# A change to a kernel

A Trainium2 kernel in Tile for eight cores. Each change is traced through the code before it is run; then its result is given, and at the end why.

## The inputs

From the reference program:

~~~python
D_MODEL = 2048
BATCH = 1
SEQ = 256
DEPTH = 1
HEAD_DIM = 64
SCALE = HEAD_DIM ** -0.5
Q_BLOCK = 128
NORM_EPS = 1e-6
NEG = -1e30
TINY = 1e-30
DIL_GROUPS = ((128, 1), (512, 4), (2048, 16))
N_DIL_GROUPS = 3
A_HEADS = 8
A_WIDTH = A_HEADS * HEAD_DIM
B_HEADS = 16
B_KV_GROUPS = 2
B_HEADS_PER_GROUP = B_HEADS // B_KV_GROUPS
CMP_LEN = 32
CMP_STRIDE = 16
CMP_HIDDEN = 256
SEL_LEN = 64
SEL_TOPK = 16
SEL_LOCAL = 2
FORCED_SCORE = 1e6
WIN = 512
B_WIDTH = B_HEADS * HEAD_DIM
C_HEADS = 8
C_VDIM = 2 * HEAD_DIM
C_WIDTH = C_HEADS * C_VDIM
N_BUCKETS = 32
BIAS_MAX_DIST = 2048
N_BIAS_A = N_DIL_GROUPS * A_HEADS
N_BIAS_HEADS = N_BIAS_A + B_HEADS + C_HEADS
D_FF = 4 * D_MODEL
N_BRANCHES = 3
IN_SPLITS = (
    3 * N_DIL_GROUPS * A_HEADS * HEAD_DIM,
    B_HEADS * HEAD_DIM,
    6 * B_KV_GROUPS * HEAD_DIM,
    3 * B_HEADS,
    C_HEADS * 2 * HEAD_DIM,
    C_HEADS * 2 * HEAD_DIM,
    C_HEADS * C_VDIM,
    N_BRANCHES * D_MODEL,
)
IN_COLS = sum(IN_SPLITS)
def setup_float32(seed: int = 0) -> dict:
    key = jax.random.key(0)
    ks = jax.random.split(key, 24)
    f32 = jnp.float32
    L = DEPTH
    def w(k, shape, fan_in):
        return jax.random.normal(k, shape, f32) * fan_in ** -0.5
    def gain(k, shape):
        return 1.0 + 0.02 * jax.random.normal(k, shape, f32)
    return {
        "x": jax.random.normal(ks[0], (BATCH, SEQ, D_MODEL), f32),
        "rel_bias": 0.2 * jax.random.normal(ks[1], (N_BUCKETS, N_BIAS_HEADS), f32),
        "w_in": w(ks[2], (L, D_MODEL, IN_COLS), D_MODEL),
        "cmp_k_pos": 0.2 * jax.random.normal(ks[3], (L, CMP_LEN, HEAD_DIM), f32),
        "cmp_v_pos": 0.2 * jax.random.normal(ks[4], (L, CMP_LEN, HEAD_DIM), f32),
        "cmp_k_w1": w(ks[5], (L, CMP_LEN * HEAD_DIM, CMP_HIDDEN), CMP_LEN * HEAD_DIM),
        "cmp_k_w2": w(ks[6], (L, CMP_HIDDEN, HEAD_DIM), CMP_HIDDEN),
        "cmp_v_w1": w(ks[7], (L, CMP_LEN * HEAD_DIM, CMP_HIDDEN), CMP_LEN * HEAD_DIM),
        "cmp_v_w2": w(ks[8], (L, CMP_HIDDEN, HEAD_DIM), CMP_HIDDEN),
        "diff_lambda": 0.1 * jax.random.normal(ks[9], (L, 4, HEAD_DIM), f32),
        "diff_norm": gain(ks[10], (L, C_VDIM)),
        "w_branch_a": w(ks[11], (L, A_WIDTH, D_MODEL), A_WIDTH),
        "w_branch_b": w(ks[12], (L, B_WIDTH, D_MODEL), B_WIDTH),
        "w_branch_c": w(ks[13], (L, C_WIDTH, D_MODEL), C_WIDTH),
        "w_out": w(ks[14], (L, D_MODEL, D_MODEL), D_MODEL),
        "norm_mix_pre": gain(ks[15], (L, D_MODEL)),
        "norm_mix_post": gain(ks[16], (L, D_MODEL)),
        "norm_mlp_pre": gain(ks[17], (L, D_MODEL)),
        "norm_mlp_post": gain(ks[18], (L, D_MODEL)),
        "w_up": w(ks[19], (L, D_MODEL, D_FF), D_MODEL),
        "w_down": w(ks[20], (L, D_FF, D_MODEL), D_FF),
    }
def setup_float32(seed=0):
    import zlib
    import numpy as np
    out = dict(_drawn_inputs(seed))
    spreads = {}
    factors = {'cmp_k_pos': 78.403,
     'diff_lambda': 3.712,
     'diff_norm': 3.6,
     'norm_mix_post': 10.626,
     'norm_mlp_pre': 36.152,
     'norm_mlp_post': 60.346,
     'cmp_v_pos': 2.842}
    for name, (base, spread) in spreads.items():
        noise = np.random.default_rng([zlib.crc32(name.encode()), seed]).standard_normal(out[name].shape)
        drawn = base * np.exp(spread * noise) if base else spread * noise
        out[name] = jnp.asarray(drawn.astype(out[name].dtype))
    for name, factor in factors.items():
        out[name] = (out[name] * factor).astype(out[name].dtype)
    return out
def setup_inputs():
    return {k: jnp.asarray(v).astype(jnp.bfloat16) for k, v in setup_float32(0).items()}
~~~

## The kernel

This version passes the check below. Parts that the changes do not touch are left out, as marked.

~~~python
import math
import numpy as np
from concourse import mybir
import concourse.bass as bass
AF = mybir.ActivationFunctionType
OP = mybir.AluOpType
AX = mybir.AxisListType
BF = mybir.dt.bfloat16
F32 = mybir.dt.float32
MESH = ("core_a", "core_b", "hbm")
GROUPS = [list(range(8))]
NEG = -1e30
EPS = 1e-6
TINY = 1e-30
def input_shard_spec():
    return {
        "cmp_k_w1": (None, None, MESH),
        "cmp_v_w1": (None, None, MESH),
        "w_branch_a": (None, None, MESH),
# ... lines 20 to 25 left out
def _bf(a):
    import ml_dtypes
    return np.ascontiguousarray(a).astype(ml_dtypes.bfloat16)
def _bucket(d):
    d = np.asarray(d)
    logd = np.log(np.maximum(d, 1).astype(np.float32) / np.float32(16))
    far = 16 + (logd / np.float32(math.log(2048 / 16)) * np.float32(16)).astype(np.int32)
    return np.where(d < 16, d, np.minimum(far, 31))
def _constants():
    ident = np.eye(128, dtype=np.float32)
    anti = ident[::-1].copy()
    shift8 = np.zeros((128, 64), np.float32)
    shift8[np.arange(64) + 64, np.arange(64)] = 8.0
    ones = np.full((128, 128), 1.0 / 128, np.float32)
    t = np.arange(256).reshape(2, 128)
    ok = (16 * np.arange(15)[None, None, :] + 31) <= t[:, :, None]
    cneg = np.zeros((2, 128, 16), np.float32)
    c01 = np.zeros((2, 128, 16), np.float32)
# ... lines 44 to 50 stand in the diff
    oh = np.zeros((36, 384), np.float32)
    b = _bucket(np.maximum(dist, 0))
    oh[b, np.arange(384)] = (dist >= 0).astype(np.float32)
    oh[32] = np.where((dist < 0) | (dist > 128), NEG, 0.0)
    oh[33] = np.where((dist < 0) | (dist % 4 != 0), NEG, 0.0)
    oh[34] = np.where((dist < 0) | (dist % 16 != 0), NEG, 0.0)
    oh[35] = np.where(dist < 0, NEG, 0.0)
    kind = np.zeros((36, 6), np.float32)
    kind[32, 0] = kind[33, 1] = kind[34, 2] = 1.0
    kind[35, 3:] = 1.0
    oh = np.concatenate([oh, kind], axis=1)
    p = np.arange(128)
    mask16 = (p[:, None] % 16 == p[None, :] % 16).astype(np.float32) / 2048.0
    return _bf(consts), _bf(oh), mask16
def kernel(tc, ins, outs):
# ... lines 66 to 68 left out
    w_in = ins["w_in"][0].rearrange("(k p) n -> p k n", p=128)
    x = ins["x"][0]
    rel = ins["rel_bias"]
# ... lines 72 to 74 left out
    mask_d = nc.inline_tensor(mask_np, name="cst_mask")
    V, S, T, G = nc.vector, nc.scalar, nc.tensor, nc.gpsimd
    es = ExitStack()
    with es:
        es.enter_context(tc.manual_schedule())
        wp = es.enter_context(tc.sbuf_pool(name="weights", bufs=1))
        sp = es.enter_context(tc.sbuf_pool(name="small", bufs=1))
        work = es.enter_context(tc.sbuf_pool(name="work", bufs=2))
        dp = es.enter_context(tc.tile_pool(name="dram", bufs=1, space=bass.MemoryType.DRAM))
        ps = es.enter_context(tc.psum_pool(name="psum", bufs=1))
        xt = [wp.tile([128, 2048], BF, name=f"xt{a}", tag=f"x{a}") for a in range(2)]
# ... lines 86 to 92 stand in the diff
        cneg = cst[:, 448:480].rearrange("p (q n) -> p q n", q=2)
        c01 = cst[:, 480:512].rearrange("p (q n) -> p q n", q=2)
        gp16 = sp.tile([16, 128], BF, name="gp16")
        S.dma_start(out=gp16[:], in_=ins["norm_mix_pre"][0].rearrange("(k p) -> k p", p=128))
        oh = sp.tile([36, 390], BF, name="oh")
        G.dma_start(out=oh[:], in_=oh_d[:])
# ... lines 99 to 101 left out
        G.dma_start(out=sm[32:33], in_=ins["diff_norm"][0].unsqueeze(0))
        for ty, nm in enumerate(("cmp_k_pos", "cmp_v_pos")):
            G.dma_start(out=sm[16 * ty:16 + 16 * ty], in_=ins[nm][0].rearrange("(j l) d -> j (l d)", l=2))
        lamv = sp.tile([128, 4, 64], BF, name="lamv")
        G.dma_start(out=lamv[:], in_=ins["diff_lambda"][0].partition_broadcast(128))
        w2k = sp.tile([128, 2, 2, 64], BF, name="w2k")
        w2v = sp.tile([128, 2, 64], BF, name="w2v")
        def rank16(t_, q, n, per):
            return bass.AP(t_.tensor, t_.offset + q * 16 * n, [[per * n, 8], [n, 16], [1, n]])
        def w2_loads():
            for q in range(2):
                for dup in range(2):
                    G.dma_start(out=w2k[:, q, dup], in_=rank16(ins["cmp_k_w2"][0], q, 64, 32))
                G.dma_start(out=w2v[:, q], in_=rank16(ins["cmp_v_w2"][0], q, 64, 32))
        junk = [wp.tile([128, 2, 1024], BF, name=f"junk{a}", tag=f"g{a}") for a in range(2)]
        kv_s = sp.tile([128, 2, 102], BF, name="kv_s")
# ... lines 118 to 123 stand in the diff
        oc_r = wp.tile([128, 8, 256], BF, name="oc_r")
        ob_s = sp.tile([128, 256], BF, name="ob_s")
        ob_r = wp.tile([128, 8, 256], BF, name="ob_r")
        sem_of = {}
        def open_cc(recvs):
            c_ = ExitStack()
            h_ = c_.enter_context(tc.collective(replica_groups=GROUPS, shared_outs=[r[:] for r in recvs], sems=len(recvs)))
            sem_of.update({id(r): (h_, s_) for r, s_ in zip(recvs, h_.sems)})
            return c_
        def xchg(dst, dst_ap, src_ap, **kw):
# ... lines 134 to 140 stand in the diff
            return [ps.tile([128, 512], F32, name=f"{name}{t}", tag=f"S{t}", bufs=2) for t in range(2)]
        wz = sp.tile([128, 512], BF, name="wz")
        V.memset(wz[:], 0.0)
        def keep_warm(n, tag="pp"):
            d_ = ps.tile([128, 512], F32, name="warmp", tag=tag, bufs=3 if tag == "pp" else None)
            for _ in range(n):
                T.matmul(d_[:], wz[:, 0:128], wz[:], start=True, stop=True)
        nhalf = sp.tile([128, 2], F32, name="nhalf")
        G.memset(nhalf[:], -0.5)
        onesf = sp.tile([128, 128], F32, name="onesf")
        G.memset(onesf[:], 1.0)
        vpad = sp.tile([128, 2, 2, 192], BF, name="vpad")
        G.memset(vpad[:], 0.0)
# ... lines 154 to 160 stand in the diff
        V.memset(epsv[:], EPS)
        warm = sp.tile([128, 1], F32, name="warm")
# ... lines 163 to 168 stand in the diff
        def norm_sq(a):
            if a == 0:
                S.activation(junk[a][:, 0], xt[a][:, 0:1024], AF.Square, accum_out=ss[:, a, 0:1])
                V.scalar_tensor_tensor(junk[a][:, 1], xt[a][:, 1024:2048], 1.0, xt[a][:, 1024:2048], OP.mult, OP.mult, accum_out=ss[:, a, 1:2])
                V.tensor_tensor(ss[:, a, 0:1], ss[:, a, 0:1], ss[:, a, 1:2], OP.add)
            else:
                S.activation(junk[a][:].rearrange("p u n -> p (u n)"), xt[a][:], AF.Square, accum_out=ss[:, a, 0:1])
            S.activation(rstd[:, a:a + 1], ss[:, a, 0:1], AF.Sqrt, scale=1.0 / 2048, bias=epsv[:])
        def norm_diag(a):
            V.reciprocal(rstd[:, a:a + 1], rstd[:, a:a + 1])
            V.tensor_scalar(diag[:, a], ident, rstd[:, a:a + 1], None, OP.mult)
        hT = wp.tile([128, 16, 256], BF, name="hT")
        gpre = sp.tile([128, 16], F32, name="gpre")
        def xpose(a, k4, on_v):
            pt = ps.tile([128, 512], F32, name="xT", tag=("S0", "S1")[k4 % 2], bufs=2)
            for k in range(4):
                T.matmul(pt[:, k * 128:k * 128 + 128], xt[a][:, (k4 * 4 + k) * 128:(k4 * 4 + k) * 128 + 128], diag[:, a], start=(k == 0), stop=(k == 3), skip_group_check=True)
            if on_v:
                V.tensor_tensor(hT[:, k4 * 4:k4 * 4 + 4, a * 128:a * 128 + 128], pt[:].rearrange("p (k t) -> p k t", k=4),
                                gpre[:, k4 * 4:k4 * 4 + 4].unsqueeze(2).to_broadcast([128, 4, 128]), OP.mult)
            else:
                for k in range(4):
                    S.activation(hT[:, k4 * 4 + k, a * 128:a * 128 + 128], pt[:, k * 128:k * 128 + 128], AF.Copy, scale=gpre[:, k4 * 4 + k:k4 * 4 + k + 1])
# ... lines 192 to 194 left out
        gpp = pp("gpp")
        T.matmul(gpp[:, 0:16], gp16[:], ident[0:16, 0:16], start=True, stop=True)
# ... lines 197 to 204 left out
        def hold(i, after):
            holds.append((i, after))
        def load(out_, in_, nbytes, run):
            d = nc.sync.dma_start(out=out_, in_=in_)
            per = run / 330.0 * (2 if run < 512 else 1)
            stream.append((d, nbytes / run * max(per, 0.44)))
            return d
        def wcols(off, n):
            return w_in[:, :, bass.ds(off, n)] if not isinstance(off, int) else w_in[:, :, off:off + n]
        A0, BQ, BKV = 0, 4608, 5632
        CQ, CK, CV, MG = 6448, 7472, 8496, 9520
# ... lines 216 to 223 stand in the diff
        def load128(dst, off):
            for kk in range(2):
                load(dst[:, kk * 8:kk * 8 + 8], wcols(pid * 128 + off, 128)[:, kk * 8:kk * 8 + 8], 1 << 18, 256)
        load128(w_qk[3], CQ)
        load128(w_qk[4], CK)
        for ty, nm in enumerate(("cmp_k_w1", "cmp_v_w1")):
            load(w1[:, ty], ins[nm][0].rearrange("(k p) n -> p k n", p=128), 1 << 17, 64)
        load128(w_vc, CV)
        load128(w_qk[5], BQ)
        xs = [sp.tile([128, 256], BF, name=f"xs{a}") for a in range(2)]
        gains = [sp.tile([128, 256], BF, name=f"gain{i}") for i in range(3)]
        mask = sp.tile([128, 128], F32, name="mask")
        later = [(mask[:], mask_d[:])]
        for a in range(2):
            later.append((xs[a][:], x[bass.ds(pid * 16 + a * 128, 16), :].rearrange("t (c f) -> c t f", c=8)))
# ... lines 239 to 252 stand in the diff
                load(w_g[i][kk // 2][:, (kk % 2) * 4:(kk % 2) * 4 + 4], wcols(pid * 256 + (MG + i * 2048), 256)[:, kk * 4:kk * 4 + 4], 1 << 18, 512)
        w_bb = wp.tile([128, 8, 256], BF, name="w_bb", tag="bb")
        w_bc = wp.tile([128, 8, 256], BF, name="w_bc", tag="bc")
        for t_, nm in ((w_bc, "w_branch_c"), (w_bb, "w_branch_b")):
            for u in range(2):
                load(t_[:, u * 4:u * 4 + 4], ins[nm][0].rearrange("(r p) n -> p r n", p=128)[:, u * 4:u * 4 + 4], 1 << 18, 512)
        w_o = wp.tile([128, 2, 2048], BF, name="w_o")
        for kk in range(2):
            for u in range(2):
                load(w_o[:, kk, u * 1024:u * 1024 + 1024], ins["w_out"][0][kk * 128:kk * 128 + 128, u * 1024:u * 1024 + 1024], 1 << 18, 2048)
        w_u = wp.tile([128, 16, 1024], BF, name="w_u")
        i_u = len(stream)
        for kk in range(16):
            load(w_u[:, kk], ins["w_up"][0][kk * 128:kk * 128 + 128], 1 << 18, 2048)
        def proj_kv(a):
            p_ = pp("kvp")
            for k in range(16):
# ... lines 270 to 275 stand in the diff
        V.tensor_copy(rb[0:32, 5:6], rel_sb[:, bass.ds(vpid + 40, 1)])
        proj_kv(0)
        for k4 in range(4):
            xpose(1, k4, k4 != 1)
        S.activation(warm[:], epsv[:], AF.Exp)
        proj_kv(1)
        xchg(kv_r, kv_r[:].rearrange("p a (r f) -> p a r f", r=8), kv_s[:], repeat="R p a f -> S p a R f")
        bt_ps = pp("bt_ps")
        T.matmul(bt_ps[0:6, 0:384], rb[:], oh[:, 0:384], start=True, stop=True)
        bt = sp.tile([6, 384], BF, name="bt")
        V.tensor_copy(bt[:], bt_ps[0:6, 0:384])
        bt_d = dp.tile([6, 384], BF, name="bt_d")
        G.dma_start(out=bt_d[:], in_=bt[:])
        bias = sp.tile([128, 6, 256], BF, name="bias")
# ... lines 290 to 296 stand in the diff
            p_ = pp("qkp")
            for k in range(16):
                T.matmul(p_[:, 0:256], w_qk[i][:, k], hT[:, k], start=(k == 0), stop=(k == 15))
            S.activation(qp[i][0:64, 0], p_[0:64, 0:256], AF.Copy, scale=0.125)
            S.activation(qp[i][64:128, 1], p_[64:128, 0:256], AF.Copy, scale=0.125)
        def proj_qk(i, scale, on_v=False, mid=None):
            p_ = pp("qkp")
            for k in range(16):
                if k == 8 and mid is not None:
                    mid()
                T.matmul(p_[:, 0:256], w_qk[i][:, k], hT[:, k], start=(k == 0), stop=(k == 15))
            if on_v:
                V.tensor_scalar(qk[i][:], p_[:, 0:256], scale, None, OP.mult)
            else:
                S.activation(qk[i][:], p_[:, 0:256], AF.Copy, scale=scale)
        def proj_v(w_, n, dst, a):
            p_ = pp("vp")
            for k in range(16):
                T.matmul(p_[:, 0:n], hT[:, k, a * 128:a * 128 + 128], w_[:, k], start=(k == 0), stop=(k == 15))
            V.tensor_copy(dst[:, a], p_[:, 0:n])
        def logits(s_, maps, b):
            for m, (q, k) in enumerate(maps):
                T.matmul(s_[0][:, m * 128:m * 128 + 128], q[:, 0:128], k[:, 0:128], start=(m == 0), stop=False, skip_group_check=True)
                T.matmul(s_[0][:, m * 128:m * 128 + 128], anti, bias[:, b[m], 128:256], start=False, stop=(m == 1), skip_group_check=True)
            for m, (q, k) in enumerate(maps):
                T.matmul(s_[1][:, m * 256:m * 256 + 256], q[:, 128:256], k[:, 0:256], start=(m == 0), stop=False, skip_group_check=True)
                T.matmul(s_[1][:, m * 256:m * 256 + 256], anti, bias[:, b[m], 0:256], start=False, stop=(m == 1), skip_group_check=True)
        def view(s_, t):
            n = (128, 256)[t]
            return s_[t][:, 0:2 * n].rearrange("p (m n) -> p m n", m=2)
        def flip(p_, dg, name, on_v):
            pf = pp(name + "p")
            for i in range(3):
                T.matmul(pf[:, i * 128:i * 128 + 128], p_[:, i * 128:i * 128 + 128], dg[min(i, 1)], start=(i == 0), stop=(i == 2), skip_group_check=True)
# ... lines 331 to 333 left out
            else:
                S.activation(t_[:], pf[:, 0:384], AF.Copy)
            return t_
        QS = ((0, 128), (128, 384))
        scr = wp.tile([128, 2048], BF, name="scr", tag="x1")
# ... lines 339 to 344 left out
        def b_pos():
            smp = pp("smp")
            T.matmul(smp[:, 0:33], sm[:], ident[0:33, 0:33], start=True, stop=True)
            V.tensor_copy(posT[:].rearrange("p t j -> p (t j)"), smp[:, 0:32])
            V.tensor_scalar(smT[:], smp[:, 32:33], 0.8, None, OP.mult)
        def b_hpos():
            hq = pp("hposp")
            for ty in range(2):
                for j in range(16):
                    T.matmul(hq[0:32, ty:ty + 1], w1[:, ty, j], posT[:, ty, j:j + 1], start=(ty == 0 and j == 0), stop=(ty == 1 and j == 15), skip_group_check=True)
            V.tensor_copy(hpos[:], hq[0:32, 0:2])
        def b_windows():
            cp = pp("cmpT", BF)
            for ty in range(2):
                for g in range(2):
                    for a in range(2):
# ... lines 361 to 363 left out
                        V.tensor_copy(dd[:], kv_r[:, a, c0:c0 + 64].unsqueeze(1).to_broadcast([128, 2, 64]))
                        T.transpose(cp[:, i * 128:i * 128 + 128], dd[:].rearrange("p a d -> p (a d)"), ident)
# ... lines 366 to 369 left out
        def b_hidden():
            hp = pp("hidp")
            for ty in range(2):
                for j in range(16):
                    T.matmul(hp[0:32, ty * 30:ty * 30 + 30].rearrange("p (g n) -> p g n", g=2), w1[:, ty, j],
                             kcT[:, ty * 2:ty * 2 + 2, 2 * j:2 * j + 225:16], start=(ty == 0 and j == 0), stop=(ty == 1 and j == 15), skip_group_check=True)
# ... lines 376 to 383 left out
            S.activation(hu[:], hu[:], AF.Tanh, scale=math.sqrt(2.0 / math.pi))
            V.scalar_tensor_tensor(hid_s[:], hu[:], 1.0, hxf, OP.add, OP.mult)
            xchg(hid_r, hid_r[:], hid_s[:], repeat="R (q p) f -> S (R p) q f", sizes={"q": 2, "p": 16, "R": 8})
            V.tensor_copy(bgate[:], kv_r[:, :, bass.ds(vpid * 6 + 768, 6)])
            S.activation(bgate[:], bgate[:], AF.Tanh, scale=0.5)
            V.tensor_scalar(bgate[:], bgate[:], 0.5, 0.5, OP.mult, OP.add)
        kT = sp.tile([128, 2, 256], BF, name="kT")
        def b_keys():
            kdup = sp.tile([128, 2, 2, 2, 64], BF, name="kdup")
            kvv = kv_r[:, :, 0:768].rearrange("p a (t g d) -> p a t g d", t=6, g=2)
            for a in range(2):
                for ty in range(2):
                    V.tensor_copy(kdup[:, a, ty, :, :], kvv[:, a, 2 + 2 * ty, bass.ds(grp, 1), :].to_broadcast([128, 2, 64]))
                V.tensor_copy(vpad[:, a, :, 64:128].unsqueeze(2), kvv[:, a, 3::2, bass.ds(grp, 1), :])
            kp = pp("kT", BF)
            for ty in range(2):
                for a in range(2):
                    o = (ty * 2 + a) * 128
                    T.transpose(kp[:, o:o + 128], kdup[:, a, ty].rearrange("p u d -> p (u d)"), ident)
# ... lines 403 to 434 left out
        def b_cmp():
            pc = sp.tile([128, 2, 2, 15], BF, name="pc")
            mc = sp.tile([128, 4], F32, name="mc")
            sc = pp("cmpl")[:, 0:64].rearrange("p (h t n) -> p h t n", h=2, t=2)
            for h in range(2):
                for t in range(2):
                    T.matmul(sc[:, h, t, 0:15], qp[5][:, h, t * 128:t * 128 + 128], kc[:], start=(h == 0 and t == 0), stop=False, skip_group_check=True)
                    T.matmul(sc[:, h, t, 0:15], ident, cneg[:, t, 0:15], start=False, stop=(h == 1 and t == 1), skip_group_check=True)
# ... lines 443 to 446 left out
            for h in range(2):
                for t in range(2):
                    V.scalar_tensor_tensor(pmB[:, h, t], pc[:, h, t], 1.0, c01[:, t, 0:15], OP.mult, OP.mult, accum_out=sumB[h][:, t, 0:1])
        def b_scale(b):
# ... lines 451 to 454 left out
            for m in (1, 2, 0):
                for t in range(2):
                    V.tensor_scalar(b.d[:, t, m], ident, b.sum[:, t, m:m + 1], None, OP.mult)
        def b_flip(b):
            b.t = [flip(b.p[:, m], (b.d[:, 0, m + 1], b.d[:, 1, m + 1]), "ptB", m == 1) for m in range(2)]
            cq = pp("ptCmp")
            for t in range(2):
                T.matmul(cq[0:15, t * 128:t * 128 + 128], b.pm[:, t], b.d[:, t, 0], start=(t == 0), stop=(t == 1), skip_group_check=True)
            b.ct = work.tile([15, 256], BF, name="ct")
            V.tensor_copy(b.ct[:], cq[0:15, 0:256])
        def b_pv(b, po):
            h = b.h
            vs = slice(64, 192) if h == 0 else slice(0, 128)
            for m in range(2):
                T.matmul(po[:, 0:256], vpad[:, 0, m, vs], b.t[m][:, 0:256], start=(h == 0 and m == 0), stop=False, skip_group_check=True)
                T.matmul(po[:, 128:256], vpad[:, 1, m, vs], b.t[m][:, 256:384], start=False, stop=False, skip_group_check=True)
            T.matmul(po[:, 0:256], vcp[:, vs], b.ct[:], start=False, stop=(h == 1), skip_group_check=True)
# ... lines 472 to 485 left out
        def c_logits():
            s_ = ps_s("sC")
            logits(s_, [(qp[3][:, m], qk[4]) for m in range(2)], (5, 5))
            return s_
        def c_soft(s_):
            for t in range(2):
                V.tensor_reduce(mC[t][:], view(s_, t), AX.X, OP.max, negate=True)
            for t, (lo, hi) in enumerate(QS):
                for m in range(2):
                    S.activation(pC[:, m, lo:hi], view(s_, t)[:, m], AF.Exp, bias=mC[t][:, m:m + 1], accum_out=sC[:, t, m:m + 1])
        def c_scale():
            c_lam2()
            V.reciprocal(sC[:], sC[:])
            for m in range(2):
                for t in range(2):
                    if m == 0:
                        V.tensor_scalar(dC[:, t, 0], ident, sC[:, t, 0:1], None, OP.mult)
                    else:
                        V.tensor_scalar(dC[:, t, 1], ident, sC[:, t, 1:2], nlam[:], OP.mult, OP.mult)
        def c_pv(ts):
            po = ps.tile([128, 512], F32, name="oC", tag="o")
            for m in range(2):
                T.matmul(po[:, 0:256], vc_[:, 0], ts[m][:, 0:256], start=(m == 0), stop=False, skip_group_check=True)
                T.matmul(po[:, 128:256], vc_[:, 1], ts[m][:, 256:384], start=False, stop=(m == 1), skip_group_check=True)
# ... lines 510 to 515 left out
        def c_rms():
            pr = pp("rmsC")
            for t in range(2):
                T.matmul(pr[:, t:t + 1], sq[:, t * 128:t * 128 + 128], ones[:, 0:1], start=(t == 0), stop=(t == 1), skip_group_check=True)
            V.tensor_scalar(rc[:], pr[:, 0:2], EPS, None, OP.add)
            G.tensor_tensor(rc[:], rc[:], nhalf[:], OP.pow)
        def c_dr():
            for t in range(2):
                V.tensor_scalar(dr[:, t], ident, rc[:, t:t + 1], None, OP.mult)
        def c_out(po):
            prb = pp("rmsCb")
            T.matmul(prb[:, 0:256], onesf[:], dr[:].rearrange("p t n -> p (t n)"), start=True, stop=True)
            rC = sp.tile([128, 256], F32, name="rC")
            S.activation(rC[:], prb[:, 0:256], AF.Copy)
            V.scalar_tensor_tensor(oc_s[:], po[:, 0:256], smT[:], rC[:], OP.mult, OP.mult)
            xchg(oc_r, oc_r[:], oc_s[:], repeat="R p f -> S p R f")
        mA2 = [None, sp.tile([128, 2], F32, name="mA2")]
        mA = [sp.tile([128, 1], F32, name=f"mA{t}") for t in range(2)]
# ... lines 534 to 550 stand in the diff
            V.tensor_reduce(mA[0][:], s_[0][:, 0:384], AX.X, OP.max, negate=True)
            V.tensor_reduce(mA2[1][:, 0:1], s_[1][:], AX.X, OP.max)
            V.tensor_reduce(mA2[1][:, 1:2], s2[:, 0:256], AX.X, OP.max)
            V.tensor_reduce(mA[1][:], mA2[1][:], AX.X, OP.max, negate=True)
            S.activation(pA[:, :, 0:128], s_[0][:, 0:384].rearrange("p (g n) -> p g n", g=3), AF.Exp, bias=mA[0][:], accum_out=sA2[:, 0, 0:1])
            S.activation(pA[:, 0:2, 128:384], view(s_, 1), AF.Exp, bias=mA[1][:], accum_out=sA2[:, 1, 0:1])
            S.activation(pA[:, 2, 128:384], s2[:, 0:256], AF.Exp, bias=mA[1][:], accum_out=sA2[:, 1, 1:2])
        def a_scale():
            V.tensor_tensor(sA2[:, 1, 0:1], sA2[:, 1, 0:1], sA2[:, 1, 1:2], OP.add)
            V.reciprocal(sA[:], sA2[:, :, 0])
            for t in range(2):
                V.tensor_scalar(dA[:, t], ident, sA[:, t:t + 1], None, OP.mult)
        def a_pv(ts):
            po = ps.tile([128, 512], F32, name="oA", tag="o")
            for g in range(3):
                T.matmul(po[0:64, 0:256], va[:, 0, g * 64:g * 64 + 64], ts[g][:, 0:256], start=(g == 0), stop=False, skip_group_check=True)
                T.matmul(po[0:64, 128:256], va[:, 1, g * 64:g * 64 + 64], ts[g][:, 256:384], start=False, stop=(g == 2), skip_group_check=True)
            S.activation(oa_s[:], po[0:64, 0:256], AF.Copy)
            xchg(oa_r, oa_r[:], oa_s[:], repeat="R (q p) f -> S (R p) q f", sizes={"q": 4, "p": 16, "R": 8})
        gt = [[wp.tile([128, 256], BF, name=f"gt{i}{a}") for a in range(2)] for i in range(3)]
        mixA = [wp.tile([128, 256], F32, name=f"mixA{a}") for a in range(2)]
        mixT = [wp.tile([128, 2, 128], BF, name=f"mixT{a}") for a in range(2)]
        h_s = [sp.tile([128, 2, 128], BF, name=f"h_s{a}") for a in range(2)]
        def gate(i, a, ns=(0, 1)):
            for n in ns:
                p_ = pp("gp")
                for k in range(16):
                    T.matmul(p_[:, 0:128], w_g[i][k // 8][:, k % 8, n * 128:n * 128 + 128], hT[:, k, a * 128:a * 128 + 128], start=(k == 0), stop=(k == 15))
                S.activation(gt[i][a][:, n * 128:n * 128 + 128], p_[:, 0:128], AF.Tanh, scale=0.5)
        def branch(i, a):
            src, w = ((oa_r, w_ba), (ob_r, w_bb), (oc_r, w_bc))[i]
            p_ = pp("brp")
            for n in range(2):
                nr = 4 if i == 0 else 8
                for r in range(nr):
                    T.matmul(p_[:, n * 128:n * 128 + 128], w[:, r, n * 128:n * 128 + 128], src[:, r, a * 128:a * 128 + 128],
                             start=(n == 0 and r == 0), stop=(n == 1 and r == nr - 1), skip_group_check=True)
            if i == 2:
                V.scalar_tensor_tensor(mixA[a][:], gt[i][a][:], 1.0, p_[:, 0:256], OP.add, OP.mult)
            else:
                tm = work.tile([128, 256], F32, name="tm", tag="tm")
                V.scalar_tensor_tensor(tm[:], gt[i][a][:], 1.0, p_[:, 0:256], OP.add, OP.mult)
                dst = mixA[a][:] if i == 1 else mixT[a][:].rearrange("p n t -> p (n t)")
                V.tensor_tensor(dst, mixA[a][:], tm[:], OP.add)
        def kpartial(lhs, nk, w, dst, rcv, scale, between=None):
            for q in range(4):
                if q in (1, 2) and between is not None:
                    next(between)
                for c0, nc_ in ((q * 2, 2),) if q < 3 else ((6, 1), (7, 1)):
                    n = nc_ * 256
                    p_ = pp("part")
                    for k in range(nk):
                        T.matmul(p_[:, 0:n], lhs(k), w(k)[:, c0 * 256:c0 * 256 + n], start=(k == 0), stop=(k == nk - 1))
                    d_ = dst[:, c0:c0 + nc_].rearrange("p k f -> p (k f)")
                    if c0 in (0, 4, 7):
                        e_ = S.activation(d_, p_[:, 0:n], AF.Copy, scale=scale)
                    else:
                        V.tensor_scalar(d_, p_[:, 0:n], scale, None, OP.mult)
            xchg(rcv, rcv[:], dst[:], rearrange="R (S t) k f -> S (k t) R f")
            return e_
        def total(rcv):
            tot = ps.tile([128, 512], F32, name="tot", tag="o")
            for r in range(8):
                T.matmul(tot[:, 0:256], ident, rcv[:, r], start=(r == 0), stop=(r == 7))
            return tot
        def total_v(rcv):
            t4 = wp.tile([128, 4, 256], F32, name="t4", tag="bb")
            t2 = wp.tile([128, 3, 256], F32, name="t2", tag="bc")
# ... lines 619 to 622 left out
        def row_sq(src, name):
            s2 = sp.tile([128, 1], F32, name=name + "s")
            jk = work.tile([128, 256], BF, name="jk", bufs=1)
            S.activation(jk[:], src[:, 0:256], AF.Square, accum_out=s2[:])
            return s2
        def row_rstd(s2, name, use_pow=False):
            pq = pp("pq")
            T.matmul(pq[:, 0:1], mask[:], s2[:], start=True, stop=True)
# ... lines 631 to 639 left out
        def mid_norm(a):
# ... lines 641 to 647 left out
            s2 = row_sq(x2[a], f"rx{a}")
# ... lines 649 to 651 left out
            r2 = row_rstd(s2, f"rx{a}", a == 0)
# ... lines 653 to 655 left out
            hp_ = pp("hp_", BF)
            for j in range(2):
                T.transpose(hp_[:, j * 128:j * 128 + 128], h2[:, j * 128:j * 128 + 128], ident)
            e_ = S.activation(h_s[a][:].rearrange("p j n -> p (j n)"), hp_[:, 0:256], AF.Copy)
            xchg(h_r[a], h_r[a][:], h_s[a][:], repeat="R p j n -> S p R j n")
# ... lines 661 to 664 left out
        proj_q2(3)
        c_lam()
        b_pos()
        proj_qk(4, 1.0, True)
        b_windows()
        b_hpos()
        proj_v(w_vc, 128, vc_, 0)
        b_hidden()
        proj_v(w_vc, 128, vc_, 1)
        proj_q2(5)
        b_keys()
        sc_ = c_logits()
        c_soft(sc_)
        b0 = b_logits(0)
# ... lines 679 to 685 stand in the diff
        b1 = b_logits(1)
# ... lines 687 to 712 stand in the diff
        y_r = [wp.tile([128, 8, 256], BF, name=f"y_r{a}", tag=f"q{a}") for a in range(2)]
# ... lines 714 to 720 stand in the diff
        branch(0, 0)
        gate(2, 1, (0,))
        hold(i_u + 5, y_part(0))
        gate(2, 1, (1,))
# ... lines 725 to 736 stand in the diff
        for kk in range(8):
            for u in range(2):
                load(w_d[kk][:, u * 1024:u * 1024 + 1024], ins["w_down"][0][kk * 128:kk * 128 + 128, u * 1024:u * 1024 + 1024], 1 << 18, 2048)
        branch(0, 1)
        S.activation(warm[:], epsv[:], AF.Sqrt)
        uT = [wp.tile([128, 8, 128], BF, name=f"uT{a}", tag=("kv", "w1")[a]) for a in range(2)]
        def mlp_up(a, b, between=None, at=(), k_outer=False):
            up = ps.tile([128, 512], F32, name="up", tag=f"S{b}", bufs=2)
            ns = range(b * 4, b * 4 + 4)
            order = [(n, kk) for kk in range(16) for n in ns] if k_outer else [(n, kk) for n in ns for kk in range(16)]
            for i, (n, kk) in enumerate(order):
                o = (n % 4) * 128
                T.matmul(up[:, o:o + 128].rearrange("p (r t) -> p r t", r=8), w_u[:, kk, n * 128:n * 128 + 128],
                         h_r[a][:, :, kk % 2, (kk // 2) * 16:(kk // 2) * 16 + 16],
                         start=(i == 0), stop=(i == 63), skip_group_check=True)
                if kk == 15 and n in at:
                    next(between)
# ... lines 754 to 759 left out
        def open_cc3():
            last_cc.append(open_cc([*z_r, *f_r]))
# ... lines 762 to 765 left out
        next(m1)
# ... lines 767 to 769 left out
        z_s = [wp.tile([128, 2048], BF, name=f"z_s{a}", tag=("vc", "va")[a]) for a in range(2)]
        z_r = [wp.tile([128, 2048], BF, name=f"z_r{a}", tag=f"q{a + 4}") for a in range(2)]
        z_piece = lambda t_, u: t_[:, 8 * ZC[u][0]:8 * ZC[u][1]].rearrange("p (k f) -> p k f", k=8)
        f_r = [wp.tile([128, 8, 256], BF, name=f"f_r{a}", tag=f"q{a}") for a in range(2)]
        f_s = [sp.tile([128, 256], BF, name=f"f_s{a}") for a in range(2)]
        last_cc = []
        def open_cc3():
# ... lines 777 to 779 left out
            sem_of.update({id(r): (h_, s_) for r, s_ in zip(tiles, h_.sems)})
            sem_of["z1"], sem_of["f1"] = (h_, h_.sems[1], h_.sems[4]), (h_, h_.sems[3], *h_.sems[5:8])
            last_cc.append(c_)
        def out_rows(a, c0, c1, eng=nc.sync):
            eng.dma_start(out=out[0][a * 128:a * 128 + 128, c0 * 256:c1 * 256], in_=f_r[a][:, c0:c1].rearrange("p c f -> p (c f)"))
        def finish0():
# ... lines 786 to 792 left out
            xchg(f_r[0], f_r[0][:], f_s[0][:], repeat="R (c t) f -> S (R t) c f", sizes={"c": 8, "t": 16, "R": 8})
            out_rows(0, 0, 8)
            yield
        def down0():
            banks = [ps.tile([128, 512], F32, name="dn", tag=t_, bufs={"S0": 2, "S1": 2, "pp": 3, "o": None}[t_]) for t_ in ("S0", "S1", "pp", "o")]
            for k in range(8):
                for q in range(4):
                    T.matmul(banks[q][:], uT[0][:, k], w_d[k][:, q * 512:q * 512 + 512], start=(k == 0), stop=(k == 7))
                if k in (0, 2):
                    next(m1)
            for q in range(4):
                if q % 2 == 0:
                    S.activation(z_s[0][:, q * 512:q * 512 + 512], banks[q][:], AF.Copy)
                else:
                    V.tensor_copy(z_s[0][:, q * 512:q * 512 + 512], banks[q][:])
            xchg(z_r[0], z_r[0][:].rearrange("p (r f) -> p r f", r=8), z_s[0][:].rearrange("p (k f) -> p k f", k=8), rearrange="R (S t) k f -> S (k t) R f")
        def down1():
            h_, *sems = sem_of["z1"]
            for q in range(4):
                for c0, c1 in ((0, 8),) if q < 3 else ((0, 4), (4, 8)):
                    n = (c1 - c0) * 64
                    p_ = pp("part")
                    for k in range(8):
                        T.matmul(p_[:, 0:n].rearrange("p (c f) -> p c f", f=64), uT[1][:, k],
# ... lines 817 to 819 left out
                    if c1 == 4:
                        V.tensor_copy(d_, p_[:, 0:n].rearrange("p (c f) -> p c f", f=64))
                    else:
                        S.activation(d_, p_[:, 0:n].rearrange("p (c f) -> p c f", f=64), AF.Copy)
                if q >= 2:
                    u = q - 2
                    inc = h_.remote_dma_broadcast_einops(zr1(u), z_piece(z_s[1], u), remote_sem=sems[u], rearrange="R (S t) k f -> S (k t) R f")
                    h_.wait_inc(sems[u], inc, acquire=[zr1(u)])
        zr1 = lambda u: z_piece(z_r[1], u)
        def finish1():
# ... lines 830 to 833 left out
            for u, (lo, hi) in enumerate(ZC):
                sl = slice(lo, hi)
                tot = ps.tile([128, 512], F32, name="tot", tag="S0", bufs=2)
                for r in range(8):
                    T.matmul(tot[:, 0:hi - lo], ident, zr1(u)[:, r], start=(r == 0), stop=(r == 7))
# ... lines 839 to 862 left out
        for i, after in holds:
# ... lines 864 to 879 left out
~~~

## The check

Each version is built for the chip and then run in the instruction-level simulator with its race detector on. The run must end, and the outputs must be finite and agree with the reference within bounds. A version can fail by a data race, a semaphore race, a deadlock, NaN or inf, wrong values, a read of memory that it has not written, or a refusal by the build. The simulator fills memory that was never written with NaN and refuses most reads of bytes that still belong to an earlier tile. Tile gives a tile its slot at its first write; tiles of one tag take their slots in the order in which the code first writes them, while other ready work may be reordered; a deadlock over slots is found when the kernel is built.

## Change 1, to the kernel above

~~~diff
--- before.py
+++ after.py
@@ -44,7 +44,8 @@
     cneg[:, :, :15] = np.where(ok, 0.0, NEG)
     c01[:, :, :15] = ok
     consts = np.concatenate(
-        [ident, anti, shift8, ones, cneg.transpose(1, 0, 2).reshape(128, 32), c01.transpose(1, 0, 2).reshape(128, 32)],
+        [ident, anti, shift8, ones, cneg.transpose(1, 0, 2).reshape(128, 32), c01.transpose(1, 0, 2).reshape(128, 32),
+         np.broadcast_to(np.array([0.125] * 3 + [1.0] * 5, np.float32), (128, 8))],
         axis=1,
     )
     dist = 255 - np.arange(384)
@@ -86,7 +87,7 @@
         nc.sync.dma_start(out=xt[0][:], in_=x[0:128])
         nc.sync.dma_start(out=xt[1][:], in_=x[128:256])
         pid = nc.sync.partition_id()
-        cst = sp.tile([128, 512], BF, name="cst")
+        cst = sp.tile([128, 520], BF, name="cst")
         S.dma_start(out=cst[:], in_=c_d[:])
         ident, anti = cst[:, 0:128], cst[:, 128:256]
         shift8, ones = cst[:, 256:320], cst[:, 320:448]
@@ -118,6 +119,8 @@
         kv_r = wp.tile([128, 2, 816], BF, name="kv_r")
         hid_s = sp.tile([32, 60], BF, name="hid_s")
         hid_r = wp.tile([128, 2, 60], BF, name="hid_r")
+        a_s = sp.tile([128, 4, 256], BF, name="a_s")
+        a_r = wp.tile([64, 8, 256], BF, name="a_r")
         oa_s = sp.tile([64, 256], BF, name="oa_s")
         oa_r = wp.tile([128, 4, 256], BF, name="oa_r")
         oc_s = sp.tile([128, 256], BF, name="oc_s")
@@ -134,7 +137,7 @@
             h_, sem = sem_of[id(dst)]
             inc = h_.remote_dma_broadcast_einops(dst_ap, src_ap, remote_sem=sem, **kw)
             h_.wait_inc(sem, inc, acquire=[dst[:]])
-        cc1 = open_cc([kv_r, hid_r, oc_r, ob_r, oa_r])
+        cc1 = open_cc([kv_r, hid_r, a_r, oc_r, ob_r, oa_r])
         def pp(name, dt=F32):
             return ps.tile([128, 512 if dt == F32 else 1024], dt, name=name, tag="pp", bufs=3)
         def ps_s(name):
@@ -154,7 +157,7 @@
         vcp = sp.tile([15, 192], BF, name="vcp")
         G.memset(vcp[:], 0.0)
         qp = {}
-        for i in (0, 3, 5):
+        for i in (3, 5):
             qp[i] = sp.tile([128, 2, 256], BF, name=f"qp{i}")
             G.memset(qp[i][:], 0.0)
         epsv = sp.tile([128, 1], F32, name="epsv")
@@ -163,6 +166,7 @@
         S.activation(warm[:], epsv[:], AF.Sqrt)
         vpid = nc.vector.partition_id()
         grp = vpid // 4
+        scl = sp.tile([128, 1], F32, name="scl")
         ss = sp.tile([128, 2, 2], F32, name="ss")
         rstd = sp.tile([128, 2], F32, name="rstd")
         diag = sp.tile([128, 2, 128], BF, name="diag")
@@ -216,8 +220,9 @@
         w_kv = wp.tile([128, 16, 102], BF, name="w_kv", tag="kv")
         for kk in range(2):
             load(w_kv[:, kk * 8:kk * 8 + 8], wcols(pid * 102 + BKV, 102)[:, kk * 8:kk * 8 + 8], 1024 * 204, 204)
-        w_qk = [wp.tile([128, 16, 128], BF, name=f"w_qk{i}", tag=f"q{i}") for i in range(6)]
-        w_va = wp.tile([128, 16, 192], BF, name="w_va", tag="va")
+        w_qk = {i: wp.tile([128, 16, 128], BF, name=f"w_qk{i}", tag=f"q{i}") for i in (3, 4, 5)}
+        w_a = [wp.tile([128, 4, 512], BF, name=f"w_a{i}", tag=("q0", "q1", "q2", "qx")[i]) for i in range(4)]
+        w_v2 = wp.tile([128, 16, 128], BF, name="w_v2", tag="va")
         w_vc = wp.tile([128, 16, 128], BF, name="w_vc", tag="vc")
         w1 = wp.tile([128, 2, 16, 32], BF, name="w1", tag="w1")
         a_off = lambda kind, g: pid * 64 + (A0 + (kind * 3 + g) * 512)
@@ -239,14 +244,14 @@
         for i, nm in enumerate(("norm_mix_post", "norm_mlp_pre", "norm_mlp_post")):
             g_ap = ins[nm][0]
             later.append((gains[i][:], bass.AP(g_ap.tensor, g_ap.offset, [[256, 8], [0, 16], [1, 256]])))
-        for tile_, half, kind, g in ((0, 0, 0, 0), (0, 1, 0, 1), (1, 0, 1, 0), (1, 1, 1, 1), (2, 0, 0, 2), (2, 1, 1, 2)):
-            load(w_qk[tile_][:, :, half * 64:half * 64 + 64], wcols(a_off(kind, g), 64), 1 << 18, 128)
-            load(*later.pop(), 1 << 16, 512)
+        for kk in range(8):
+            load(w_a[kk // 2][:, (kk % 2) * 2:(kk % 2) * 2 + 2], wcols(pid * 512 + A0, 512)[:, kk * 2:kk * 2 + 2], 1 << 18, 1024)
+        load(w_v2[:, :, 0:64], wcols(a_off(2, 2), 64), 1 << 18, 128)
         w_ba = wp.tile([128, 4, 256], BF, name="w_ba")
-        for g in range(3):
-            load(w_va[:, :, g * 64:g * 64 + 64], wcols(a_off(2, g), 64), 1 << 18, 128)
-            load(w_ba[:, g], rank16(ins["w_branch_a"][0], g, 256, 64), 1 << 16, 512)
-        load(w_ba[:, 3], rank16(ins["w_branch_a"][0], 3, 256, 64), 1 << 16, 512)
+        for g in range(4):
+            later.append((w_ba[:, g], rank16(ins["w_branch_a"][0], g, 256, 64)))
+        for o_, i_ in later:
+            load(o_, i_, 1 << 16, 512)
         w_g = [[wp.tile([128, 8, 256], BF, name=f"w_g{i}{u}", tag=f"g{i * 2 + u}") for u in range(2)] for i in range(3)]
         for i in (2, 1, 0):
             for kk in range(4):
@@ -270,6 +275,7 @@
                 T.matmul(p_[:, 0:102], hT[:, k, a * 128:a * 128 + 128], w_kv[:, k], start=(k == 0), stop=(k == 15))
             V.tensor_copy(kv_s[:, a], p_[:, 0:102])
         rb = sp.tile([36, 6], BF, name="rb")
+        V.tensor_copy(scl[:], cst[:, bass.ds(vpid + 512, 1)])
         V.tensor_copy(rb[32:36], oh[32:36, 384:390])
         V.tensor_copy(rb[0:32, 0:3].unsqueeze(2), rel_sb[:, 0:24].rearrange("p (g r) -> p g r", g=3)[:, :, bass.ds(vpid, 1)])
         V.tensor_copy(rb[0:32, 3:5], rel_sb[:, bass.ds(vpid * 2 + 24, 2)])
@@ -290,7 +296,7 @@
         b_ap = bt_d[:]
         w2_loads()
         G.dma_start(out=bias[:], in_=bass.AP(b_ap.tensor, b_ap.offset, [[1, 128], [384, 6], [1, 256]]))
-        qk = {i: sp.tile([128, 256], BF, name=f"qk{i}") for i in (1, 2, 4)}
+        qk = {i: sp.tile([128, 256], BF, name=f"qk{i}") for i in (4,)}
         va = sp.tile([128, 2, 192], BF, name="va")
         vc_ = sp.tile([128, 2, 128], BF, name="vc_")
         def proj_q2(i):
@@ -534,17 +540,37 @@
         sA2 = sp.tile([128, 2, 2], F32, name="sA2")
         sA = sp.tile([128, 2], F32, name="sumA")
         dA = sp.tile([128, 2, 128], BF, name="dA")
-        k2s = sp.tile([64, 256], BF, name="k2s")
+        pa = {}
+        def a_proj(b, k0, k1):
+            if k0 == 0:
+                pa[b] = pp("ap")
+            for k in range(k0, k1):
+                for t in range(2):
+                    lhs = w_a[k // 4][:, k % 4].rearrange("p (h d) -> p h d", h=8)[:, :, (2 * b + t) * 16:(2 * b + t) * 16 + 16]
+                    T.matmul(pa[b][:, t * 256:t * 256 + 256], lhs, hT[:, k], start=(k == 0 and t == 0), stop=(k == 15 and t == 1), skip_group_check=True)
+            if k1 == 16:
+                S.activation(a_s[:, 2 * b:2 * b + 2].rearrange("p t f -> p (t f)"), pa[b][:], AF.Copy, scale=scl[:])
+                if b == 1:
+                    xchg(a_r, a_r[:], a_s[:], rearrange="R (S p) t f -> S (t p) R f")
+        def a_v2(a):
+            p_ = pp("vp")
+            for k in range(16):
+                T.matmul(p_[:, 0:64], hT[:, k, a * 128:a * 128 + 128], w_v2[:, k, 0:64], start=(k == 0), stop=(k == 15))
+            V.tensor_copy(va[:, a, 128:192], p_[:, 0:64])
+        def a_vT():
+            vp = pp("vT", BF)
+            for a in range(2):
+                for g in range(2):
+                    o = (a * 2 + g) * 64
+                    T.transpose(vp[:, o:o + 64], a_r[:, 6 + g, a * 128:a * 128 + 128], ident[0:64, 0:64])
+            V.tensor_copy(va[:, :, 0:128], vp[:, 0:256].rearrange("p (a n) -> p a n", a=2))
         def a_logits():
-            k2p = pp("k2p")
-            T.matmul(k2p[0:64, 0:256], shift8, qk[2][:], start=True, stop=True)
-            V.tensor_copy(k2s[:], k2p[0:64, 0:256])
             s_ = ps_s("sA")
-            logits(s_, [(qp[0][:, h], qk[1]) for h in range(2)], (0, 1))
-            T.matmul(s_[0][:, 256:384], qk[2][0:64, 0:128], k2s[:, 0:128], start=False, stop=False, skip_group_check=True)
+            logits(s_, [(a_r[:, h], a_r[:, 3 + h]) for h in range(2)], (0, 1))
+            T.matmul(s_[0][:, 256:384], a_r[:, 2, 0:128], a_r[:, 5, 0:128], start=False, stop=False, skip_group_check=True)
             T.matmul(s_[0][:, 256:384], anti, bias[:, 2, 128:256], start=False, stop=True, skip_group_check=True)
             s2 = pp("sA2")
-            T.matmul(s2[:, 0:256], qk[2][0:64, 128:256], k2s[:, 0:256], start=True, stop=False)
+            T.matmul(s2[:, 0:256], a_r[:, 2, 128:256], a_r[:, 5, 0:256], start=True, stop=False)
             T.matmul(s2[:, 0:256], anti, bias[:, 2, 0:256], start=False, stop=True)
             return s_, s2
         def a_soft(s_, s2):
@@ -679,7 +705,7 @@
         b_hsel()
         b_soft(b0)
         b_compressed()
-        proj_q2(0)
+        a_proj(0, 0, 8)
         c_scale()
         tC = [flip(pC[:, m], (dC[:, 0, m], dC[:, 1, m]), "ptC", m == 1) for m in range(2)]
         b_cmp()
@@ -687,26 +713,33 @@
         poC = c_pv(tC)
         c_sq(poC)
         b_scale(b0)
-        proj_qk(1, 1.0, mid=c_rms)
+        a_proj(0, 8, 12)
+        c_rms()
+        a_proj(0, 12, 16)
         b_soft(b1)
         c_dr()
-        proj_qk(2, 0.125, mid=lambda: c_out(poC))
+        a_proj(1, 0, 8)
+        c_out(poC)
+        a_proj(1, 8, 16)
         b_flip(b0)
         b_scale(b1)
         poB = ps.tile([128, 512], F32, name="oB", tag="o")
         b_pv(b0, poB)
-        sa_ = a_logits()
+        a_v2(0)
         b_flip(b1)
-        a_soft(*sa_)
-        proj_v(w_va, 192, va, 0)
+        a_v2(1)
         b_pv(b1, poB)
         V.tensor_copy(ob_s[:], poB[:, 0:256])
         xchg(ob_r, ob_r[:], ob_s[:], repeat="R p f -> S p R f")
-        proj_v(w_va, 192, va, 1)
+        gate(2, 0, (0,))
+        sa_ = a_logits()
+        a_soft(*sa_)
+        a_vT()
+        gate(2, 0, (1,))
+        gate(1, 0, (0,))
         a_scale()
-        gate(2, 0, (0,))
         tA = [flip(pA[:, g], (dA[:, 0], dA[:, 1]), "ptA", g % 2 == 1) for g in range(3)]
-        gate(2, 0, (1,))
+        gate(1, 0, (1,))
         a_pv(tA)
         cc1.close()
         y_s = [wp.tile([128, 8, 256], BF, name=f"y_s{a}", tag=("vc", "va")[a]) for a in range(2)]
@@ -714,7 +747,6 @@
         h_r = [wp.tile([128, 8, 2, 128], BF, name=f"h_r{a}", tag=f"q{a + 2}") for a in range(2)]
         cc2 = open_cc([*y_r, *h_r])
         y_part = lambda a: kpartial(lambda k: mixT[a][:, k], 2, lambda k: w_o[:, k], y_s[a], y_r[a], 0.5)
-        gate(1, 0)
         gate(0, 0)
         branch(2, 0)
         branch(1, 0)
@@ -725,12 +757,12 @@
         gate(1, 1)
         m0 = mid_norm(0)
         next(m0)
+        gate(0, 1, (0,))
+        next(m0)
         branch(2, 1)
+        gate(0, 1, (1,))
         next(m0)
-        gate(0, 1, (0,))
         branch(1, 1)
-        next(m0)
-        gate(0, 1, (1,))
         hold(i_u + 14, next(m0))
         w_d = [wp.tile([128, 2048], BF, name=f"w_d{kk}", tag=("x0", "x1", "g4", "g5", "g2", "g3", "g0", "g1")[kk]) for kk in range(8)]
         i_d = len(stream)
~~~

### Trace

1. Hunks in order.
- `consts` gains 8 columns; `cst` becomes `[128, 520]`.
- New `a_s` `[128,4,256]` and `a_r` `[64,8,256]`. `cc1` gets a sixth receive tile, hence a sixth semaphore.
- `qp[0]`, `qk[1]`, `qk[2]`, `k2s` go; `scl` `[128,1]` F32 comes.
- `w_qk` becomes a dict over 3, 4, 5. `w_a[0..3]` take tags q0, q1, q2, qx; `w_v2` takes tag va.
- The loads are rewritten and `later` is drained by a loop.
- `a_proj`, `a_v2`, `a_vT` are new; `a_logits` reads `a_r`.
- The main order changes: `a_proj` pieces around C and B work, and `gate`, `branch` and `next(m0)` moved.

2. Constants. The old widths are 128+128+64+128+32+32 = 512, so the new columns are 512..519. `V.tensor_copy(scl[:], cst[:, bass.ds(vpid + 512, 1)])` reads 512 for core 0 and 519 for core 7, inside 520. `vpid` is set before that line and `cst` is loaded by `S.dma_start`. Values are 0.125 for cores 0 to 2 and 1.0 for 3 to 7, exact in bf16. The old slices keep their places.

3. Which columns does a core project? `wcols(pid * 512 + A0, 512)` with `A0` 0 gives core R block R. By `a_off`, block `kind*3+g` holds 8 heads of 64: 0..2 are q, 3..5 are k, 6 and 7 are v of groups 0 and 1. Block 8, v of group 2, comes through `a_off(2, 2)` = `pid*64 + 4096` into `w_v2[:, :, 0:64]`. All nine blocks are covered, and the q blocks are exactly those scaled by 0.125.

4. Loads. For `kk=0`, tile 0 rows 0:2 get k 0:2; for `kk=3`, tile 1 rows 2:4 get k 6:8; for `kk=7`, tile 3 rows 2:4 get k 14:16. The reader uses `w_a[k // 4][:, k % 4]`, so k=6 reads tile 1 row 2, which matches. Each is 128·2·512·2 = 262144 bytes, `1 << 18`. `later` had 6 entries and gains 4 `w_ba` quarters; all 10 are issued, so nothing of `mask`, `xs`, `gains` or `w_ba` is lost. Loads before: 12+7 = 19; now: 8+1+10 = 19. `i_u = len(stream)` is computed anyway. The unwritten half of `w_v2` is never read: `a_v2` takes `w_v2[:, k, 0:64]`.

5. `a_proj` operands. `lhs` takes 8 heads by 16 columns, 128 stationary columns in two free dims (step 64, then 1), K=128. Output is `pa[b][:, t*256:...]`, 128 by 256 fp32. An operand takes partitions from dim 0 and steps elements in later dims, which this pattern does. Whether the builder restricts a two-dim stationary free pattern is not shown. Output partition is `h*16 + dd`, with d = `(2b+t)*16 + dd`.

6. Accumulation over one bank. Does t=1 at k=0, with `start=False`, add to stale data? By the Trainium skill's PSUM page, a `first_mm` matmul clears the bits of the whole 2 KiB bank in the quadrants written. The t=0 matmul writes all four quadrants, so t=1 finds clear bits and overwrites. From k=1 both halves add. Work placed between the pieces uses other tiles, and two live tiles have different banks. No second start hits this bank.

7. Evacuation. `S.activation(..., AF.Copy, scale=scl[:])` uses a `[128,1]` SBUF scale, a legal pointer operand, and writes 512 elements to `a_s[:, 2b:2b+2]`. Both calls precede the exchange, sent only for `b == 1`.

8. Exchange. `"R (S p) t f -> S (t p) R f"`: source partition S·16+p goes to core S at partition t·16+p, slot R. With step 5, core S holds `a_r[d, R, token]` for its own head, d = 16t+p over 64 rows. Senders 0..7 fill all 8 slots. `a_r` is in the list given to `open_cc`, so `sem_of` has its own semaphore, and `wait_inc` acquires `a_r[:]`. No increment from another exchange can meet that wait. `a_s` and `a_r` have untagged slots used once, so no reuse race arises.

9. `a_logits`. Maps are `a_r[:,0]`/`a_r[:,3]` and `a_r[:,1]`/`a_r[:,4]`; the third is `a_r[:,2]`/`a_r[:,5]`. Both operands start at partition 0 with K=64, and biases 0, 1, 2 are kept. Columns 256:384 of `s_[0]` had their bits cleared by the m=0 start and so are overwritten first. Does a K=64 write next to the K=128 `anti` write meet the rule about different row tiles? Both start at row 0 and share rows 0 to 63, so they are not disjoint row tiles running side by side.

10. `va`. `a_vT` transposes `[64,128]` with a 64 by 64 identity to `[128,64]` in a BF tile; offsets (a,g) are 0, 64, 128, 192. The copy reads 0:256 as two 128s into `va[:, :, 0:128]`, and `a_v2` fills 128:192. All 192 columns are written before `a_pv`.

11. Tag `pp` has three slots and `pa[0]` stays live across `c_scale`, two flips, `b_cmp` and `c_rms`. Would a later `pp` tile need `pa[0]`'s slot and lock? A strict ring would. The earlier order tests this: `s2 = pp("sA2")` was followed by three `pp` tiles in `b_flip(b1)`, and `s2` was read only afterwards in `a_soft`, behind the `V.tensor_copy` of `ct` that needs the third. Under a ring that version could not pass the build, so slots are taken as they become free. Now `pa` holds one slot; each printed tile (`ptC`, `cmpl`, `rmsC`, `rmsCb`) has its readers written in its own function before the next is allocated. Two free slots suffice. `c_lam2` and `b_logits` are left out in whole or part and cannot be checked. `pa[0]` is read before `pa[1]` is allocated.

12. Bank `o`: `oC` is last read in `c_out`, before `poB` is first written; `oB` is read into `ob_s` before `a_pv`. PSUM remains 3+2+2+1 = 8 banks.

13. Tag reuse. `y_r[0]`, `y_r[1]` and `h_r[0]` take q0, q1, q2 after `w_a` was last read in `a_proj(1, 8, 16)`, well before `cc2`. `y_s[1]` takes va after `a_v2(1)`. The 4096-byte sizes agree.

14. Reordered tail. `gate(1, 0)` is split into n=0 and n=1, both before `branch(1, 0)`; `gate(0, 1)` halves both precede `branch(0, 1)`. Branch order stays 2, 1, 0 for each a, so `mixA` is written before it is added to. `next(m0)` is still called four times, the last feeding `hold(i_u + 14, ...)`; the loads that gates and branches need stand before `i_u`, so the hold makes no cycle. `total_v` uses tags bb and bc, and `next(m0)` now precedes `branch(2, 1)`: could it wait on `w_bb` or `w_bc`? The summed `y_r[0]` is what the norm begins from. Had its first piece used those tags, the old order, whose first `next(m0)` also preceded `branch(2, 1)`, would have locked. The body is left out, so this closes only by inference.

15. Removed names. `qp[0]`, `qk[1]`, `qk[2]`, `k2s`, `w_va` have no printed reader left. `c_logits` uses `qp[3]`, `qk[4]`; `b_cmp` uses `qp[5]`.

16. Space. Growth: qx 4096, `a_r` 4096, `a_s` 2048, `cst` 16, `scl` 4. Savings: va tag 2048, `qp[0]` 1024, two `qk` 1024, `k2s` 512. Net is about 5.5 KiB before padding. Several tiles are left out, so the total cannot be formed.

17. Weighing. No printed line gives a fault. The riskiest new access is the read of `a_r` in `a_logits`, closed by `h_.wait_inc(sem, inc, acquire=[dst[:]])` on its own semaphore. What remains is space, the two-dim stationary pattern, and slot waits in unprinted bodies. The forecast is a pass.

Verdict before the run: it passes the check (chance of passing: 82 in 100).

### Result

The version was refused by the build.

~~~text
AssertionError: matmul: the stationary operand (lhsT) lowers to [[2048, 128], [64, 8], [1, 16]], which must be a [K, M] pattern with exactly one free dimension (got 3 dims including the partition dim); slice or rearrange lhsT so its free dims merge (the compiler back end: "RHS AP can only have one free dimension")
~~~

## Trying a fix

The build refuses the stationary pattern `[[2048, 128], [64, 8], [1, 16]]`. Step 5 of the trace left this limit open. In `a_proj`, `w_a` has 4*512 = 2048 elements a partition, and `lhs` takes 16 columns from each of 8 heads, 64 apart. The free dimensions cannot merge because 16 differs from 64. A repair needs 128 columns in one dimension, still head by head for `(S p)`. Step 4 supplies them: column 4m+j is head m//16 and d = 4*(m%16)+j. Core S then holds d = 4p+t at row 16t+p. Q and K share that order, so their products are unchanged. V of groups 0 and 1 is to return to plain d beside `w_v2`; here the copy in `a_vT` reorders it. This needs no extra tile and no short DMA runs. No other printed stationary operand has the slip.

~~~diff
--- before.py
+++ after.py
@@ -547,5 +547,5 @@
             for k in range(k0, k1):
                 for t in range(2):
-                    lhs = w_a[k // 4][:, k % 4].rearrange("p (h d) -> p h d", h=8)[:, :, (2 * b + t) * 16:(2 * b + t) * 16 + 16]
+                    lhs = w_a[k // 4][:, k % 4, 2 * b + t:512:4]
                     T.matmul(pa[b][:, t * 256:t * 256 + 256], lhs, hT[:, k], start=(k == 0 and t == 0), stop=(k == 15 and t == 1), skip_group_check=True)
             if k1 == 16:
@@ -564,5 +564,9 @@
                     o = (a * 2 + g) * 64
                     T.transpose(vp[:, o:o + 64], a_r[:, 6 + g, a * 128:a * 128 + 128], ident[0:64, 0:64])
-            V.tensor_copy(va[:, :, 0:128], vp[:, 0:256].rearrange("p (a n) -> p a n", a=2))
+            for a in range(2):
+                for g in range(2):
+                    o = (a * 2 + g) * 64
+                    V.tensor_copy(va[:, a, g * 64:g * 64 + 64].rearrange("q (p t) -> q t p", t=4),
+                                  vp[:, o:o + 64].rearrange("q (t p) -> q t p", t=4))
         def a_logits():
             s_ = ps_s("sA")
~~~

Each `lhs` becomes one free dimension, step 4 and count 128, ending at column 511 at most. The four copies place stored column 16t+p at 4p+t, so all of `va` has one order and `w_ba` keeps its rows. New risk is small: stepped writes to SBUF with two free dimensions. The refusal may have hidden a fault in space, in the waits for `pp` slots, or in the new exchange. A pass is more likely than not. Chance of passing: 79 in 100.

The patched version was refused by the build.

~~~text
ValueError: Not enough space for pool "work" with 16.625 kb per partition, max_allocated=0 in MemoryType.SB. There was 16.4375 kb per partition left
Pool allocated at kernel.py:83
~~~

### A second try, on top of the first

The run shows that the first fault is gone: the stationary refusal no longer appears, and a shortage that it hid now shows. Pool "work" needs 16.625 kb per partition and 16.4375 kb is left, so 0.1875 kb, or 192 bytes, is missing. The change's growth in the other pools is the cause: tag `qx` and `a_r` add 4096 bytes each and `a_s` adds 2048, against smaller savings. A repair has to free 192 bytes. `a_s` is first written in `a_proj(0, 12, 16)`, after `proj_v(w_vc, 128, vc_, 1)` made the last read of `w_vc`. The next printed tile of tag `vc` is `y_s[0]`, written after the exchange of `a_s`. So `a_s` fits that 4096-byte slot in time and in size. `a_r` is read longer, and shrinking `work` would touch left-out lines.

~~~diff
--- before.py
+++ after.py
@@ -120,5 +120,4 @@
         hid_s = sp.tile([32, 60], BF, name="hid_s")
         hid_r = wp.tile([128, 2, 60], BF, name="hid_r")
-        a_s = sp.tile([128, 4, 256], BF, name="a_s")
         a_r = wp.tile([64, 8, 256], BF, name="a_r")
         oa_s = sp.tile([64, 256], BF, name="oa_s")
@@ -542,4 +541,5 @@
         dA = sp.tile([128, 2, 128], BF, name="dA")
         pa = {}
+        a_s = wp.tile([128, 4, 256], BF, name="a_s", tag="vc")
         def a_proj(b, k0, k1):
             if k0 == 0:
~~~

Pool "small" loses 2048 bytes and tag `vc` keeps its 4096, so "work" fits with 1856 bytes to spare before padding. First writes of `vc` run `w_vc`, `a_s`, `y_s[0]`, `z_s[0]`, and each predecessor's last use needs nothing later. A left-out tile of that tag could upset this. Waits for `pp` slots and the new exchange are still untested. These risks weigh less than the space gained. Chance of passing: 80 in 100.

The patched version passed the check.

The run confirms that the build accepts the step-4 operand, that the pools fit, and that the values and the race detector pass; the patched version was not run on a chip. The patch cures the fault and adds four reordering copies in place of one. In `vc`, `a_s` now precedes `y_s[0]`. The second try's "shrinking `work` would touch left-out lines" is false: `b.ct = work.tile([15, 256], BF, name="ct")` is printed. That no left-out tile of tag `vc` stands in the way of `a_s` cannot be read from the printed lines; there the try rests on the run alone.

## Why change 1 failed

The deciding rule comes from the message: outside `perf_mode=DoubleRow`, which takes a 3D pattern, a stationary operand must have exactly one free dimension once its free dims merge. The two here would merge only if the outer step equalled the inner count times the inner step. Before the change `w_qk[i][:, k]` gave 128 neighbouring columns, which meet it.

The second rule is the build's: the pools must fit together in one partition's space, so a pool sized last can fail for growth in the others. In a pool with `bufs=1`, a shared tag whose tiles give no `bufs` of their own costs the largest of its tiles once.

On a chip. The build refuses this version, so no program exists and nothing reaches a chip.

The trace in hindsight. Step 5 found the two free dims and left open whether the build takes them: "Whether the builder restricts a two-dim stationary free pattern is not shown". It leaned on the rule that later dims step elements along the partition. The Trainium skill's page "SBUF — State Buffer" does say that, but a pattern legal for operands in general need not be legal for a stationary one. The code gave a warning: printed stationary operands such as `w_qk[i][:, k]` have one free dim, while moving ones such as `kcT[:, ty * 2:ty * 2 + 2, 2 * j:2 * j + 225:16]` have two. Step 17 listed the risk and still forecast a pass. Its "No printed line gives a fault" is false: the printed line that makes `lhs` is the one refused.

Step 16 was right that space was open. Its sum holds: 10260 less 4608 is 5652 bytes, about 5.5 KiB. The second refusal came from that growth.

Neither refusal turns on the waits for `pp` slots in step 11.

To carry over. When a change slices the stationary operand of a matmul, write its free pattern as step and count and see whether it merges into one dimension; a slice of 16 out of every 64 columns does not, a plain stride does.
